# A change to a kernel

A Trainium2 kernel in raw Bass for eight cores. Each change is traced through the code before it is run; then its result is given, and at the end why.

## The inputs

From the reference program:

~~~python
D_MODEL = 1024
BATCH = 1
SEQ = 1024
DEPTH = 1
HEAD_DIM = 64
NSA_HEADS = 8
NSA_KV = 2
SWA_HEADS = 8
SWA_KV = 2
SWA_WINDOW = 128
NSA_CMP_LEN = 32
NSA_CMP_STRIDE = 16
NSA_CMP_HIDDEN = 4 * HEAD_DIM
NSA_SEL_LEN = 64
NSA_TOP_N = 16
NSA_WINDOW = 512
BLOCK_Q = 128
SEL_Q_BLOCK = 64
D_FF = 4 * D_MODEL
LN_EPS = 1e-5
NEG_INF = -1e30
FORCE_SCORE = 1e9
NSA_Q = NSA_HEADS * HEAD_DIM
NSA_KVW = NSA_KV * HEAD_DIM
SWA_Q = SWA_HEADS * HEAD_DIM
SWA_KVW = SWA_KV * HEAD_DIM
IN_SIZES = (NSA_Q, NSA_KVW, NSA_KVW, NSA_KVW, NSA_KVW, NSA_KVW, NSA_KVW, 3 * NSA_HEADS, SWA_Q, SWA_KVW, SWA_KVW, D_MODEL, D_MODEL)
IN_COLS = sum(IN_SIZES)
kernel_name = "nsa_swa_sink_hybrid_deepnorm"
_drawn_inputs = setup_inputs
def setup_inputs(seed: int = 0) -> dict:
    key = jax.random.key(seed)
    ks = jax.random.split(key, 18)
    beta = (8.0 * DEPTH) ** -0.25
    def nrm(k, shape, scale):
        return jax.random.normal(k, shape, jnp.float32) * scale
    return {
        "x": nrm(ks[0], (BATCH, SEQ, D_MODEL), 1.0),
        "w_in": nrm(ks[1], (DEPTH, D_MODEL, IN_COLS), D_MODEL ** -0.5),
        "cmp_pos_k": nrm(ks[2], (DEPTH, NSA_CMP_LEN, HEAD_DIM), 0.02),
        "cmp_w1_k": nrm(ks[3], (DEPTH, NSA_CMP_LEN, HEAD_DIM, NSA_CMP_HIDDEN), (NSA_CMP_LEN * HEAD_DIM) ** -0.5),
        "cmp_w2_k": nrm(ks[4], (DEPTH, NSA_CMP_HIDDEN, HEAD_DIM), NSA_CMP_HIDDEN ** -0.5),
        "cmp_pos_v": nrm(ks[5], (DEPTH, NSA_CMP_LEN, HEAD_DIM), 0.02),
        "cmp_w1_v": nrm(ks[6], (DEPTH, NSA_CMP_LEN, HEAD_DIM, NSA_CMP_HIDDEN), (NSA_CMP_LEN * HEAD_DIM) ** -0.5),
        "cmp_w2_v": nrm(ks[7], (DEPTH, NSA_CMP_HIDDEN, HEAD_DIM), NSA_CMP_HIDDEN ** -0.5),
        "sink_logits": nrm(ks[8], (DEPTH, SWA_HEADS), 0.5),
        "w_branch_a": nrm(ks[9], (DEPTH, NSA_Q, D_MODEL), beta * NSA_Q ** -0.5),
        "w_branch_b": nrm(ks[10], (DEPTH, SWA_Q, D_MODEL), beta * SWA_Q ** -0.5),
        "w_out": nrm(ks[11], (DEPTH, D_MODEL, D_MODEL), beta * D_MODEL ** -0.5),
        "ln1_g": 1.0 + nrm(ks[12], (DEPTH, D_MODEL), 0.02),
        "ln1_b": nrm(ks[13], (DEPTH, D_MODEL), 0.02),
        "w_up": nrm(ks[14], (DEPTH, D_MODEL, D_FF), D_MODEL ** -0.5),
        "w_down": nrm(ks[15], (DEPTH, D_FF, D_MODEL), beta * D_FF ** -0.5),
        "ln2_g": 1.0 + nrm(ks[16], (DEPTH, D_MODEL), 0.02),
        "ln2_b": nrm(ks[17], (DEPTH, D_MODEL), 0.02),
    }
def setup_inputs(seed=0):
    import zlib
    import numpy as np
    out = dict(_drawn_inputs(seed))
    spreads = {}
    factors = {'cmp_pos_k': 8.0,
     'cmp_w1_k': 8.0,
     'cmp_w2_k': 7.933,
     'cmp_pos_v': 8.0,
     'cmp_w1_v': 3.642,
     'sink_logits': 8.0,
     'ln1_g': 2.774,
     'ln2_g': 8.172,
     'ln2_b': 8.219,
     'ln1_b': 6.667}
    for name, (base, spread) in spreads.items():
        noise = np.random.default_rng([zlib.crc32(name.encode()), seed]).standard_normal(out[name].shape)
        drawn = base * np.exp(spread * noise) if base else spread * noise
        out[name] = __import__('jax').numpy.asarray(drawn.astype(out[name].dtype))
    for name, factor in factors.items():
        out[name] = (out[name] * factor).astype(out[name].dtype)
    return out
~~~

## The kernel

This version passes the check below. Parts that the changes do not touch are left out, as marked.

~~~python
from contextlib import ExitStack
import numpy as np
import concourse.bass as bass
from concourse import mybir
F32 = mybir.dt.float32
F32R = mybir.dt.float32r
ALU = mybir.AluOpType
ACT = mybir.ActivationFunctionType
CORES = 8
P = 128
SEQ = 1024
D_MODEL = 1024
HEAD_DIM = 64
HEADS = 8
KV = 2
R = HEADS // KV
CMP_LEN = 32
CMP_STRIDE = 16
CMP_HIDDEN = 4 * HEAD_DIM
# ... lines 20 to 23 left out
MASKED = 2.0 ** 100
ALPHA = 2.0 ** 0.25
BRANCHES = 3
HALF = 512
KT = D_MODEL // P
KB = SEQ // P
OWN = SEQ - P
CB = SEQ // CMP_STRIDE
CT = CMP_LEN * HEAD_DIM // P
# ... lines 33 to 60 left out
UNITS = ([(f"kv{i}", 2, 2 * P) for i in range(KT // 2)] + [("kb", KT, P)]
# ... lines 62 to 69 left out
U = {name: n for n, (name, _, _) in enumerate(UNITS)}
# ... lines 71 to 78 left out
HI_RING = ([(43 + 8 * i, 0, LAST, 0) for i in range(3)] + [(169 + 8 * i, 0, U["q3"], 0) for i in range(2)]
           + [(186, LATE + 2, LAST, LATE)] + [(at, U["up0"], LAST, U["out0"]) for at in (123, 139)])
WHOLE = [n for n, (name, _, _) in enumerate(UNITS) if name.startswith("out")]
SPLIT = [n for n in range(len(UNITS)) if n not in WHOLE]
def ring(places, members):
    slots, before, uses, holder, count = {}, {}, {}, {}, {}
# ... lines 85 to 88 left out
        before[n] = holder.get(slot)
        uses[n] = count.get(slot, 0)
        holder[slot] = n
        count[slot] = uses[n] + 1
# ... lines 93 to 96 left out
HI_SLOT, HI_BEFORE, _ = ring(HI_RING, SPLIT)
def attention_units():
    units, seg, block = [], 0, 0
    for kind, g in (("swa", 0), ("swa", 1), ("slc", 0), ("wc", 0), ("slc", 1), ("wc", 1)):
# ... lines 101 to 119 left out
HIDDEN_PIECES = 4 * 4
# ... lines 121 to 127 left out
def attention_order():
    keys = [sum(n for _, _, n, _ in u["row"]) for u, _ in PARTS]
    work = {"project_kw": [6.4], "project_ks": [5.2] * 2,
            "scores": [0.08 * (len(u["row"]) - 1) + 2 * (n + 64 * (len(u["row"]) - 1)) / 2400 for (u, _), n in zip(PARTS, keys)], "maxima": [0.1 * len(u["row"]) + n / 960 for (u, _), n in zip(PARTS, keys)],
            "exp": [0.28 * len(u["row"]) + n / 1200 for (u, _), n in zip(PARTS, keys)], "sums": [0.07] * len(PARTS),
            "scale": [0.18 * len(u["row"]) + n / 1000 for (u, _), n in zip(PARTS, keys)],
            "turn": [0.43] * BLOCKS, "high": [0.48] * BLOCKS, "low": [0.6] * BLOCKS, "weigh": [0.43] * BLOCKS,
# ... lines 135 to 148 stand in the diff
    eager = {"split_high": -0.3, "split_low": -0.3, "piece": -0.1, "branch_b": -0.1, "branch_a": -0.1,
             "project_kw": -0.2, "project_ks": -0.2}
    engine_of = {kind: engine for engine, kinds in engines.items() for kind in kinds}
# ... lines 152 to 161 left out
    def split(n, half):
        return {"split_low": sum(part <= (n, half) for part in BESIDE)}
    def needs(kind, n):
        if kind in ("scores", "maxima", "exp", "sums", "scale"):
# ... lines 166 to 171 left out
        if kind in ("turn", "high", "low", "weigh"):
# ... lines 173 to 178 left out
        return {"project_kw": lambda: {"piece": HIDDEN_PIECES, **split(U["kw"], 1)},
                "project_ks": lambda: {"project_kw": 1, **split(U["ks"], 1)},
                "out_part": lambda: {"weigh": STEP_END[n] + 1, "out": n}, "out": lambda: {"out_part": n + 1},
                "o_high": lambda: {"out": n + 1}, "o_low": lambda: {"o_high": n + 1},
# ... lines 183 to 189 stand in the diff
                "cmp_low": lambda: {"cmp_high": 1},
                "piece": lambda: {"project_ks": 2 * (gate >= 0), **split(PIECE_UNITS[n // 4], n % 4 // 2),
                                  "hidden_out": gate >= 0, "gate_out": max(0, gate) // KT},
# ... lines 193 to 202 left out
    while any(len(ends[kind]) < len(work[kind]) for kind in work):
        ready = []
        for engine, kinds in engines.items():
# ... lines 206 to 211 left out
        _, _, engine, kind, n, start = min(ready)
        free[engine] = start + work[kind][n]
        ends[kind].append(free[engine])
# ... lines 215 to 221 stand in the diff
        return nc.alloc_sbuf_tensor_at(name, shape, dt, offset=base + int(at * 1024))
    def sem(name):
        return ctx.enter_context(nc.semaphore(name))
    ident = sb("ident", 0, [P, P])
# ... lines 226 to 231 left out
    pos_t = sb("pos_t", 0.75, [P, 2, CT])
# ... lines 233 to 265 left out
    k_hi, k_lo = ({"swa": sb(f"k_{part}_swa", KEYS["swa"][0] + 2 * i, [P, KV, SWA_KEYS], F32R)} for i, part in enumerate(("hi", "lo")))
    k_wc = {k: sb(f"k_wc{i}", KEYS["win"][0] + 5.5 * i, [P, KV, WIN_KEYS + CB], F32R) for i, k in enumerate(("hi", "lo"))}
    for k, part in ((k_hi, "hi"), (k_lo, "lo")):
# ... lines 269 to 272 left out
    VALUE_KINDS = [1 + (b >= WIN0 // P) + (b >= SWA0 // P) for b in range(KB)]
    TURNED_TOKENS = P * VALUE_KINDS.count(1)
# ... lines 275 to 283 stand in the diff
    g_u = sb("g_u", 161, [P, 2 * CMP_HIDDEN])
    g_out = sb("g_out", 163, [P, 2 * CMP_HIDDEN])
# ... lines 286 to 306 left out
    ps = ctx.enter_context(nc.psum_tensor("ps", [P, 8, HALF], F32))
    def wide(bank):
        return ps[:, bank:bank + 2, :].rearrange("p a b -> p (a b)")
    KC_BANK, VC_BANK, KB_BANK, Q_BANK, HIDDEN_BANK = 0, 2, 4, (5, 6), 7
    QT_BANK = {"swa": 4, "nsa": 7}
    GT_BANK, CMP_BANK, KW_BANK, KS_BANK = 4, 4, 2, 5
    IDLE_BANK = 7
    VT_BANK = 0
    VALUES = [((3,), 5), ((4,), 6), ((0, 1, 2), 1), ((5,), 2), ((6,), 0), ((7,), 1)]
    TURNED_GROUP = [blocks[0] for blocks, _ in VALUES].index(0)
    Y_BANK, MT_BANK = (0, 2), 4
# ... lines 318 to 322 left out
    unit_done = sem("unit_done")
    x_loaded = [sem(f"x_loaded{part}") for part in range(len(X_PARTS))]
    idle_ready = sem("idle_ready")
    xh_ready = sem("xh_ready")
    xl_ready = sem("xl_ready")
    own_copied = sem("own_copied")
# ... lines 329 to 336 stand in the diff
    key_in = sem("key_in")
    sink_neg_ready = sem("sink_neg_ready")
    seen_ready = sem("seen_ready")
    distance_step = sem("distance_step")
    t_slc_ready = sem("t_slc_ready")
    t_swa_ready = sem("t_swa_ready")
# ... lines 343 to 349 stand in the diff
    k_hi_ready = {what: sem(f"k_hi_ready_{what}") for what in KEYS}
    k_lo_ready = {what: sem(f"k_lo_ready_{what}") for what in KEYS}
    q_copied = [sem(f"q_copied_{m}") for m in MIXERS]
# ... lines 353 to 358 stand in the diff
    gelu_ready = sem("gelu_ready")
    g_turn_done = sem("g_turn_done")
# ... lines 361 to 415 left out
    def unit(buffers, slots, n):
        _, tiles, cols = UNITS[n]
# ... lines 418 to 420 left out
        return buffers[slots[n]][:, 0:tiles * cols].rearrange("p (t c) -> p t c", t=tiles)
    def raw_of(n):
        return unit(w_raw, RAW_SLOT, n)
# ... lines 424 to 430 stand in the diff
        return unit(w_lo, RAW_SLOT, n)
    def probs(u):
        return {"swa": p_swa[u["g"]], "slc": p_slc, "wc": p_wc}[u["kind"]]
# ... lines 434 to 448 left out
    def value_block(u, i):
        what, b, _ = u["blocks"][i]
# ... lines 451 to 457 left out
    def keys_in(keys, what, rows, g, half):
        if what == "slc":
            return keys[what][rows, g, half, :]
        part = keys[what][rows, g, :]
# ... lines 462 to 464 left out
    def halves_of(n):
        tiles = UNITS[n][1] if n < U["up0"] else 4
        return slice(0, tiles // 2), slice(tiles // 2, tiles)
    def value_slots(group):
        blocks, bank = VALUES[group]
        first, end = V_SLOT[blocks[0]], V_SLOT[blocks[-1] + 1]
# ... lines 471 to 475 left out
    def _(sp):
        def load_unit(n):
# ... lines 478 to 487 left out
            elif n > INPUT_READ:
                sp.wait_ge(unit_done, INPUT_READ + 1)
# ... lines 490 to 492 left out
        for part, (k, cols) in enumerate(X_PARTS):
            if part == 0 or (k % 2 == 0 and k > 0):
                load_unit(U["kv0"] + k // 2)
            sp.dma_start(x_raw[:, k, cols], x_t[k][:, cols]).then_inc(x_loaded[part], 16)
# ... lines 497 to 499 left out
        for i in range(4):
            sp.dma_start(ln_rows[:, 2 * i:2 * i + 2, :],
                         ln[i].partition_broadcast(P).rearrange("p (h c) -> p h c", c=HALF)).then_inc(ln_in[i // 2], 16)
# ... lines 503 to 505 left out
        sp.dma_start(xres[:, :], x_own).then_inc(xres_in, 16)
        for n in range(U["up0"], len(UNITS)):
            load_unit(n)
        for part, cols in enumerate(SUM_PARTS):
            sp.wait_ge(shifted, len(QUARTERS) + part + 1)
            sp.dma_start(out[:, cols], final[:, cols]).then_inc(stored, 16)
# ... lines 512 to 529 stand in the diff
        pool.wait_ge(q_turned, 2)
        pool.dma_start(t_slc[:, :], key_token.partition_broadcast(P)).then_inc(key_in, 16)
        pool.wait_ge(query_in, 16)
        pool.wait_ge(key_in, 16)
        pool.tensor_scalar(t_slc[:, :], t_slc[:, :], query[:, :], -1.0, ALU.subtract, ALU.mult).then_inc(distance_step, 1)
        pool.wait_ge(distance_step, 1)
        pool.affine_select(out=t_slc[:, :], in_=t_slc[:, :], pattern=[[-1, SEQ]], compare_op=ALU.is_ge,
                           fill=MASKED, base=OWN, channel_multiplier=1).then_inc(t_slc_ready, 1)
        pool.wait_ge(t_slc_ready, 1)
        pool.affine_select(out=t_swa[:, :], in_=t_slc[:, SWA0:SEQ], pattern=[[1, SWA_KEYS]], compare_op=ALU.is_gt,
                           fill=MASKED, base=0, channel_multiplier=-1).then_inc(t_swa_ready, 1)
        pool.wait_ge(absent_blocks, 1)
        pool.affine_select(out=t_cmp[:, :], in_=t_cmp[:, :], pattern=[[-CMP_STRIDE, CB]], compare_op=ALU.is_ge,
                           fill=MASKED, base=OWN - (CMP_LEN - 1), channel_multiplier=1).then_inc(t_cmp_ready, 1)
        pool.wait_ge(unit_done, U["cmp_w1_3"] + 1)
# ... lines 545 to 547 left out
        pool.affine_select(out=t_win[:, :], in_=t_slc[:, WIN0:SEQ], pattern=[[1, WIN_KEYS]], compare_op=ALU.is_gt,
                           fill=MASKED, base=0, channel_multiplier=-1).then_inc(t_win_ready, 1)
# ... lines 550 to 560 left out
        for _, n in ORDER["pool"]:
            scale(*PARTS[n])
    @block.scalar
    def _(act):
        def split(n):
            for half in range(2):
                split_half(n, half)
        def split_half(n, half):
            act.wait_ge(w_loaded[RAW_SLOT[n]], 16 * (RAW_USE[n] + 1))
            done_before = HI_RING[HI_SLOT[n]][3]
            if HI_BEFORE[n] is not None:
                act.wait_ge(unit_done, HI_BEFORE[n] + 1)
            elif done_before:
                act.wait_ge(unit_done, done_before)
            tiles = halves_of(n)[half]
            act.activation(hi_of(n)[:, tiles], unit(w_raw, RAW_SLOT, n)[:, tiles], ACT.Copy).then_inc(w_hi_ready, 1)
        def keys_high(what, bank, copies=range(2 * KV), half=0):
            for copy in copies:
                g, to = divmod(copy, 2)
                rows = slice(g * HEAD_DIM, (g + 1) * HEAD_DIM)
                act.activation(keys_in(k_hi, what, slice(to * HEAD_DIM, (to + 1) * HEAD_DIM), g, half),
                               keys_out(what, bank, rows), ACT.Copy).then_inc(k_hi_ready[what], 1)
        def queries_high(m):
            act.wait_ge(q_turned, MIXERS.index(m) + 1)
            for head in range(HEADS):
                rows = slice((head % 2) * HEAD_DIM, (head % 2 + 1) * HEAD_DIM)
                act.activation(q_st[m][rows, head, :], ps[rows, QT_BANK[m], (head // 2) * P:(head // 2 + 1) * P],
                               ACT.Copy, scale=query_scale(m, head)).then_inc(q_hi_ready, 1)
        def values_high(group):
            if group < len(VALUES) - 1:
                act.wait_ge(v_done, group + 1)
            else:
                act.wait_ge(unit_done, U["v1"] + 1)
# ... lines 594 to 617 stand in the diff
        queries_high("swa")
# ... lines 619 to 632 stand in the diff
            act.activation(g_u[:, :], g_t[:, :], ACT.Tanh, scale=float(GELU_IN)).then_inc(tanh_done, 1)
        def gelu_turned():
            act.wait_ge(g_turn_done, 1)
            act.activation(g_turned[:, :, :, :], ps[:, GT_BANK, :].rearrange("p (a b c) -> p a b c", a=2, b=2),
                           ACT.Copy).then_inc(g_turned_ready, 1)
        def compressed_high():
            act.wait_ge(cmp_done, 1)
            act.activation(k_hi["cmp"][:, :, :], ps[:, CMP_BANK, 0:KV * CB].rearrange("p (g c) -> p g c", g=KV),
                           ACT.Copy).then_inc(cmp_hi_ready, 1)
            act.activation(v_cmp[:, :, 0:HEAD_DIM], cmp_values, ACT.Copy).then_inc(cmp_hi_ready, 1)
# ... lines 643 to 651 left out
        def turned_high(t, u, i):
            rows = CB if u["blocks"][i][0] == "cmp" else P
# ... lines 654 to 656 left out
            act.activation(pt_hi[t % PT_RING][0:rows, :, :],
                           ps[0:rows, T_BANKS[t % 2], :].rearrange("p (r q) -> p r q", r=R),
                           ACT.Copy).then_inc(pt_hi_ready, 1)
# ... lines 660 to 665 left out
        def output_high(step):
            u = CLOSING[STEP_END[step]]
            tiles = slice(2 * u["g"], 2 * u["g"] + 2)
# ... lines 669 to 675 left out
        for kind, n in ORDER["act"]:
# ... lines 677 to 686 left out
            elif kind == "ks_high":
# ... lines 688 to 690 left out
                else:
                    act.wait_ge(unit_done, U["ks"] + 1)
                keys_high("slc", KS_BANK + half, [copy], half)
            elif kind == "kw_high":
                act.wait_ge(unit_done, U["kw"] + 1)
# ... lines 696 to 698 left out
                act.activation(warm[:, :], eps[:, :], ACT.Exp).then_inc(exp_warm, 1)
            elif kind == "sigmoid":
# ... lines 701 to 706 stand in the diff
                gelu_tanh()
            elif kind == "gelu_turned":
# ... lines 709 to 715 left out
        for half in range(2):
            act.wait_ge(merged_turned, half + 1)
            act.activation(turned[:, half * HT:(half + 1) * HT, :],
                           ps[:, MT_BANK + half, :].rearrange("p (t q) -> p t q", t=HT), ACT.Copy).then_inc(mt_ready, 1)
# ... lines 720 to 725 left out
        for q in range(len(QUARTERS)):
            act.wait_ge(h_turned, q + 1)
            act.activation(turned_hi[:, q * QT:(q + 1) * QT, :],
                           ps[:, HT_BANK[q], 0:QUARTER].rearrange("p (t q) -> p t q", t=QT), ACT.Copy).then_inc(ht_hi_ready, 1)
# ... lines 730 to 762 left out
    def _(dve):
        def split(n):
            for half in range(2):
                split_half(n, half)
        def split_half(n, half):
            dve.wait_ge(w_hi_ready, low_parts(n, half))
            tiles = halves_of(n)[half]
            dve.tensor_tensor(lo_of(n)[:, tiles], unit(w_raw, RAW_SLOT, n)[:, tiles], hi_of(n)[:, tiles],
                              ALU.subtract).then_inc(w_lo_ready, 1)
        def keys_low(what, bank, copies=range(2 * KV), half=0):
            dve.wait_ge(k_hi_ready[what], 2 * KV * (half + 1))
            for copy in copies:
                g, to = divmod(copy, 2)
                rows = slice(g * HEAD_DIM, (g + 1) * HEAD_DIM)
                dve.tensor_tensor(keys_in(k_lo, what, slice(to * HEAD_DIM, (to + 1) * HEAD_DIM), g, half),
                                  keys_out(what, bank, rows), keys_in(k_hi, what, rows, g, half),
                                  ALU.subtract).then_inc(k_lo_ready[what], 1)
        def queries_low(m):
            dve.wait_ge(q_hi_ready, HEADS * (MIXERS.index(m) + 1))
            for head in range(HEADS):
                rows = slice((head % 2) * HEAD_DIM, (head % 2 + 1) * HEAD_DIM)
                other = slice((1 - head % 2) * HEAD_DIM, (2 - head % 2) * HEAD_DIM)
                dve.scalar_tensor_tensor(out=q_st[m][other, head, :],
                                         in0=ps[rows, QT_BANK[m], (head // 2) * P:(head // 2 + 1) * P],
                                         scalar=query_scale(m, head), in1=q_st[m][rows, head, :],
                                         op0=ALU.mult, op1=ALU.subtract).then_inc(q_lo_ready, 1)
        def values_low(group):
            dve.wait_ge(v_hi_ready, group + 1)
# ... lines 791 to 836 stand in the diff
                          ALU.is_ge, ALU.mult).then_inc(absent_blocks, 1)
        dve.wait_ge(seen_ready, 1)
        dve.wait_ge(gate_ready, 1)
        cmp_gates = gate[:, :].rearrange("p (h b) -> p h b", b=BRANCHES)[:, :, 0]
        dve.tensor_scalar(cmp_gates, cmp_gates, seen[:, :], None, ALU.mult).then_inc(gate_fixed, 1)
        def gelu_cube():
            dve.wait_ge(hidden_copied, 1)
            dve.tensor_tensor(g_t[:, :], g_in[:, :], g_in[:, :], ALU.mult).then_inc(gelu_step, 1)
            dve.wait_ge(gelu_step, 1)
            dve.tensor_scalar(g_t[:, :], g_t[:, :], 0.044715, 1.0, ALU.mult, ALU.add).then_inc(gelu_step, 1)
            dve.wait_ge(gelu_step, 2)
            dve.tensor_tensor(g_t[:, :], g_t[:, :], g_in[:, :], ALU.mult).then_inc(gelu_step, 1)
        def gelu_end():
            dve.wait_ge(tanh_done, 1)
            dve.tensor_scalar(g_u[:, :], g_u[:, :], 1.0, 0.5, ALU.add, ALU.mult).then_inc(gelu_step, 1)
            dve.wait_ge(gelu_step, 4)
            dve.tensor_tensor(g_out[:, :], g_u[:, :], g_in[:, :], ALU.mult).then_inc(gelu_ready, 1)
        def compressed_low():
            dve.wait_ge(cmp_hi_ready, 2)
            dve.tensor_tensor(k_lo["cmp"][:, :, :], ps[:, CMP_BANK, 0:KV * CB].rearrange("p (g c) -> p g c", g=KV),
                              k_hi["cmp"][:, :, :], ALU.subtract).then_inc(cmp_lo_ready, 1)
            dve.tensor_tensor(v_cmp[:, :, HEAD_DIM:2 * HEAD_DIM], cmp_values, v_cmp[:, :, 0:HEAD_DIM],
                              ALU.subtract).then_inc(cmp_lo_ready, 1)
        TABLE = {"swa": (t_swa, t_swa_ready), "slc": (t_slc, t_slc_ready), "win": (t_win, t_win_ready),
                 "cmp": (t_cmp, t_cmp_ready)}
        def maxima(u, r):
            if TURNED_BEFORE[u["number"]]:
                dve.wait_ge(probs_turned, TURNED_BEFORE[u["number"]])
            elif u["kind"] == "swa":
                dve.wait_ge(unit_done, U["cmp_w1_3"] + 1)
            else:
                dve.wait_ge(unit_done, INPUT_READ + 1)
# ... lines 869 to 887 left out
        def turned_low(t, u, i):
            rows = CB if u["blocks"][i][0] == "cmp" else P
# ... lines 890 to 901 left out
        def output_low(step):
            u = CLOSING[STEP_END[step]]
            m, tiles = u["mixer"], slice(2 * u["g"], 2 * u["g"] + 2)
# ... lines 905 to 907 left out
        for kind, n in ORDER["dve"]:
# ... lines 909 to 937 left out
        for half, cols in enumerate(halves):
# ... lines 939 to 986 left out
        for q, cols in enumerate(QUARTERS):
# ... lines 988 to 1017 left out
    def _(pe):
        def product(outs, stat_hi, stat_lo, moving_hi, moving_lo, first, last):
            for n, (stat, moving) in enumerate(((stat_hi, moving_hi), (stat_hi, moving_lo), (stat_lo, moving_hi))):
                for to, columns in zip(outs, range(len(outs))):
                    done = pe.matmul(to, stat, moving[columns], start=first and n == 0, stop=last and n == 2)
            return done
# ... lines 1024 to 1036 left out
        def stay_warm(count):
            for _ in range(count):
                pe.matmul(ps[:, IDLE_BANK, :], idle[:, 0:P], idle[:, :], start=True, stop=True)
        pe.wait_ge(idle_ready, 1)
        stay_warm(11)
        for part, (k, cols) in enumerate(X_PARTS):
            n, t = U["kv0"] + k // 2, k % 2
            edges = [slice(c, c + HALF) for c in range(cols.start, cols.stop, HALF)]
            for kind, bank in enumerate((KC_BANK, VC_BANK)):
                columns = slice(kind * P, (kind + 1) * P)
                outs = [ps[:, bank + c.start // HALF, :] for c in edges]
                for hi_w, hi_x in ((True, True), (False, True), (True, False)):
                    if kind == 0 and hi_x:
                        if hi_w:
                            pe.wait_ge(w_hi_ready, 2 * n + t + 1)
                            pe.wait_ge(xh_ready, part + 1)
                        else:
                            weights_ready(n, t)
                    elif kind == 0:
                        pe.wait_ge(xl_ready, part + 1)
                    for to, c in zip(outs, edges):
                        done = pe.matmul(to, (hi_of if hi_w else lo_of)(n)[:, t, columns], (xh if hi_x else xl)[:, k, c],
                                         start=k == 0 and hi_w and hi_x, stop=k == KT - 1 and not hi_x)
# ... lines 1060 to 1066 stand in the diff
            for t in range(KT // 2):
                weights_ready(n, t)
# ... lines 1069 to 1071 left out
            done.then_inc(unit_done, 1)
        def turn_queries(m):
            side = MIXERS.index(m)
            pe.wait_ge(q_copied[side], 1)
# ... lines 1076 to 1083 stand in the diff
            done = product([ps[:, VT_BANK, 0:TURNED_TOKENS]], hi_of(n)[:, t, 0:P], lo_of(n)[:, t, 0:P],
                           [xh[:, k, 0:TURNED_TOKENS]], [xl[:, k, 0:TURNED_TOKENS]], k == 0, k == KT - 1)
        done.then_inc(vt_done, 1)
        for group, (blocks, bank) in enumerate(VALUES):
# ... lines 1088 to 1094 stand in the diff
                pe.wait_ge(vt_copied, 1)
                for b in blocks:
# ... lines 1097 to 1103 left out
            for k in range(KT):
# ... lines 1105 to 1107 left out
                if b == KB - 1 and t == KT // 2 - 1:
                    done.then_inc(unit_done, 1)
            if b < KB - 1:
                done.then_inc(v_done, 1)
            if group == 0:
                pe.wait_ge(k_lo_ready["swa"], 2 * KV)
                turn_queries("swa")
        def project_window_keys():
            pe.wait_ge(v_lo_ready, TURNED_GROUP + 2)
            project_keys(U["kw"], [ps[:, KW_BANK + half, 0:WIN_KEYS // 2] for half in range(2)], WIN0,
                         WIN_KEYS // 2).then_inc(unit_done, 1)
# ... lines 1119 to 1124 stand in the diff
                for f in range(2):
                    at = (2 * kind + f) * P
                    done = pe.transpose(ps[:, GT_BANK, at:at + P], g_out[:, at:at + P], ident[:, :])
            done.then_inc(g_turn_done, 1)
        def compress():
# ... lines 1130 to 1138 left out
        def scores(u, r):
# ... lines 1140 to 1170 left out
        def turn_probs(t, u, i):
            what, _, at = u["blocks"][i]
            rows = CB if what == "cmp" else P
# ... lines 1174 to 1183 left out
        def weigh_values(t):
            u, i = ALL_BLOCKS[t]
            rows = CB if u["blocks"][i][0] == "cmp" else P
            pe.wait_ge(pt_lo_ready, t + 1)
            first = u["opens"] and i == 0
# ... lines 1189 to 1197 left out
        def piece_of_unit(piece):
            n, quarter = PIECE_UNITS[piece // 4], piece % 4
            tiles = UNITS[n][1] // 4
            return n, range(quarter * tiles, (quarter + 1) * tiles)
        def hidden_piece(piece):
            n, tiles = piece_of_unit(piece)
            i = n - U["cmp_w1_0"]
# ... lines 1205 to 1216 stand in the diff
            c, k = divmod(piece - HIDDEN_PIECES, KT)
            n, (t,) = piece_of_unit(piece)
            if c == 0 and k == 0:
                pe.wait_ge(hidden_copied, 1)
# ... lines 1221 to 1226 left out
            if t == KT // 2 - 1:
                done.then_inc(unit_done, 1)
        def branch_product(m, half, k):
# ... lines 1230 to 1238 left out
            if half == 1 and t == 1:
                done.then_inc(unit_done, 1)
            elif half == 0 and k == HEADS // 2 - 1:
                done.then_inc(y_half_done, 1)
        for kind, n in ORDER["pe"]:
# ... lines 1244 to 1248 left out
                weigh_values(n)
            elif kind == "project_kw":
# ... lines 1251 to 1256 stand in the diff
                compress()
            elif kind == "branch_b":
# ... lines 1259 to 1330 left out
        for _ in range(5):
# ... lines 1332 to 1381 left out
def weight_units(w_in, cmp_w1_k, cmp_w1_v, w_branch_a, w_branch_b, w_out, w_up, w_down):
    def tiles(w, row0, count, col0, cols):
        part = w[row0:row0 + count * P, col0:col0 + cols]
        return np.ascontiguousarray(part.reshape(count, P, cols).transpose(1, 0, 2))
# ... lines 1386 to 1390 left out
    w1 = [w.reshape(CMP_LEN * HEAD_DIM, CMP_HIDDEN) for w in (cmp_w1_k, cmp_w1_v)]
    sources = {"q": (queries, 2), "v": (values, 2), "gate": (gates, 2), "up": (w_up, 2)}
    found = []
    for name, count, cols in UNITS:
        if name in single:
            found.append(tiles(w_in, 0, count, single[name], cols))
            continue
# ... lines 1398 to 1404 stand in the diff
            found.append(tiles(w_in, i * count * P, count, COL_KC, cols))
        elif kind in ("out", "down"):
# ... lines 1407 to 1411 left out
def kernel(x, w_in, cmp_pos_k, cmp_w1_k, cmp_w2_k, cmp_pos_v, cmp_w1_v, cmp_w2_v, sink_logits,
# ... lines 1413 to 1416 left out
    shared = {f"w_{name}": array for (name, _, _), array in zip(UNITS, units)}
    w2 = np.concatenate([cmp_w2_k[0], cmp_w2_k[0], cmp_w2_v[0]], axis=1)
# ... lines 1419 to 1424 stand in the diff
    for core in range(CORES):
        own = slice(core * P, (core + 1) * P)
# ... lines 1427 to 1435 left out
    nc = bacc.Bacc("TRN2", target_bir_lowering=False, num_devices=1)
# ... lines 1437 to 1442 stand in the diff
~~~

## The check

Each version is built for the chip and then run in the instruction-level simulator with its race detector on. The run must end, and the outputs must be finite and agree with the reference within bounds. A version can fail by a data race, a semaphore race, a deadlock, NaN or inf, wrong values, a read of memory that it has not written, or a refusal by the build. The simulator fills memory that was never written with NaN and refuses most reads of bytes that still belong to an earlier tile.

## Change 1, to the kernel above

~~~diff
--- before.py
+++ after.py
@@ -135,14 +135,14 @@
             "out_part": [0.48] * len(STEP_END), "out": [0.7] * len(STEP_END),
             "o_high": [0.27] * len(STEP_END), "o_low": [0.34] * len(STEP_END),
             "ks_high": [0.48] * 4 * KV, "ks_low": [0.6] * 4 * KV, "kw_high": [1.3], "kw_low": [1.6],
-            "hidden_out": [0.48], "gelu_cube": [1.7], "gelu_tanh": [0.5], "gelu_end": [1.1], "gelu_turn": [0.43], "exp_table": [1.4], "sigmoid": [2.3, 0.95],
+            "shared_out": [0.6], "shared_add": [0.86], "hidden_out": [0.6], "gelu_cube": [1.7], "gelu_tanh": [0.5], "gelu_end": [1.1], "gelu_turn": [0.43], "exp_table": [1.4], "sigmoid": [2.3, 0.95],
             "gelu_turned": [0.48], "compress": [0.9], "cmp_high": [0.32], "cmp_low": [0.4],
             "piece": [0.64] * PIECES, "gate_out": [0.48] * 4,
             "split_high": [UNITS[n][1] * UNITS[n][2] / 2150 for n, _ in BESIDE],
             "split_low": [UNITS[n][1] * UNITS[n][2] / 1800 for n, _ in BESIDE],
             "branch_b": [0.64] * HEADS, "branch_a": [0.64] * FIRST_A}
-    engines = {"pe": ("project_kw", "project_ks", "gelu_turn", "compress", "turn", "weigh", "scores", "piece", "branch_b", "branch_a"),
-               "act": ("out_part", "o_high", "hidden_out", "gelu_tanh", "gelu_turned", "cmp_high", "ks_high", "kw_high",
+    engines = {"pe": ("project_kw", "project_ks", "shared_add", "gelu_turn", "compress", "turn", "weigh", "scores", "piece", "branch_b", "branch_a"),
+               "act": ("out_part", "o_high", "shared_out", "hidden_out", "gelu_tanh", "gelu_turned", "cmp_high", "ks_high", "kw_high",
                        "high", "exp", "gate_out", "exp_table", "sigmoid", "split_high"),
                "dve": ("out", "o_low", "gelu_cube", "gelu_end", "cmp_low", "kw_low", "low", "sums", "maxima", "ks_low",
                        "split_low"), "pool": ("scale",)}
@@ -183,7 +183,8 @@
                 "ks_high": lambda: {"project_ks": n // (2 * KV) + 1},
                 "ks_low": lambda: {"ks_high": 2 * KV * (n // (2 * KV) + 1)},
                 "kw_high": lambda: {"project_kw": 1}, "kw_low": lambda: {"kw_high": 1},
-                "hidden_out": lambda: {"piece": HIDDEN_PIECES}, "gelu_cube": lambda: {"hidden_out": 1},
+                "shared_out": lambda: {"piece": HIDDEN_PIECES}, "shared_add": lambda: {"shared_out": 1},
+                "hidden_out": lambda: {"shared_add": 1}, "gelu_cube": lambda: {"hidden_out": 1},
                 "gelu_tanh": lambda: {"gelu_cube": 1}, "gelu_end": lambda: {"gelu_tanh": 1},
                 "gelu_turn": lambda: {"gelu_end": 1}, "gelu_turned": lambda: {"gelu_turn": 1},
                 "compress": lambda: {"gelu_turned": 1}, "cmp_high": lambda: {"compress": 1},
@@ -215,7 +216,7 @@
         order[engine].append((kind, n))
     return order
 ORDER = attention_order()
-def layer(nc, x_t, x_own, key_token, query_token, weights, cmp_w2, cmp_pos, sinks, ln, out):
+def layer(nc, x_t, x_own, key_token, query_token, weights, cmp_w2, cmp_pos, first_pos, sinks, ln, out):
     ctx = ExitStack()
     base = 16512
     def sb(name, at, shape, dt=F32):
@@ -275,9 +276,10 @@
     V_SLOT = [KV * sum(VALUE_KINDS[:b]) for b in range(KB + 1)]
     v_all = sb("v_all", 169, [P, V_SLOT[KB], 2 * HEAD_DIM], F32R)
     v_cmp = sb("v_cmp", 185, [CB, KV, 2 * HEAD_DIM], F32R)
-    cx_raw = [sb(f"cx_raw{i}", 131 + 8 * i, [P, CT, KV * CB]) for i in range(2)]
-    cx_lo = [sb(f"cx_lo{i}", 131 + 8 * i, [P, CT, KV * CB], F32R) for i in range(2)]
-    cx_hi = [sb(f"cx_hi{i}", 147 + 8 * i, [P, CT, KV * CB], F32R) for i in range(2)]
+    pos_rows = sb("pos_rows", 145, [CMP_STRIDE, 2, P])
+    pos_step = sb("pos_step", 146, [P, 2, CT // 2])
+    cx_lo = [sb(f"cx_lo{i}", 131 + 4.5 * i, [P, CT // 2, KV * CB + 1], F32R) for i in range(2)]
+    cx_hi = [sb(f"cx_hi{i}", 147 + 4.5 * i, [P, CT // 2, KV * CB + 1], F32R) for i in range(2)]
     vt_rows = sb("vt_rows", 163, [P, TURNED_TOKENS])
     g_in = sb("g_in", 157, [P, 2 * CMP_HIDDEN])
     g_t = sb("g_t", 159, [P, 2 * CMP_HIDDEN])
@@ -329,8 +331,11 @@
     ident_step = sem("ident_step")
     ident_ready = sem("ident_ready")
     eps_ready = sem("eps_ready")
-    edge_ready = sem("edge_ready")
     pos_in = sem("pos_in")
+    pos_rows_in = sem("pos_rows_in")
+    pos_step_ready = sem("pos_step_ready")
+    pos_step_hi_ready = sem("pos_step_hi_ready")
+    pos_step_lo_ready = sem("pos_step_lo_ready")
     w2_in = sem("w2_in")
     sinks_in = sem("sinks_in")
     query_in = sem("query_in")
@@ -343,7 +348,6 @@
     t_win_ready = sem("t_win_ready")
     absent_blocks = sem("absent_blocks")
     t_cmp_ready = sem("t_cmp_ready")
-    cx_ready = sem("cx_ready")
     cx_hi_ready = sem("cx_hi_ready")
     cx_lo_ready = sem("cx_lo_ready")
     selected_half_done = sem("selected_half_done")
@@ -353,6 +357,8 @@
     q_turned = sem("q_turned")
     q_hi_ready = sem("q_hi_ready")
     q_lo_ready = sem("q_lo_ready")
+    shared_copied = sem("shared_copied")
+    shared_added = sem("shared_added")
     hidden_copied = sem("hidden_copied")
     gelu_step = sem("gelu_step")
     tanh_done = sem("tanh_done")
@@ -424,7 +430,9 @@
     def block_tokens(kind, g, parity):
         rows = wide((KC_BANK, VC_BANK)[kind])[g * HEAD_DIM:(g + 1) * HEAD_DIM, :]
         return bass.AP(tensor=rows.tensor, offset=rows.offset + parity,
-                       ap=[list(rows.ap[0]), [2, CT], [CMP_STRIDE, CB - 1]])
+                       ap=[list(rows.ap[0]), [2, CT // 2], [CMP_STRIDE, CB]])
+    def block_columns(cx, kind, g, parity):
+        return cx[kind][parity * HEAD_DIM:(parity + 1) * HEAD_DIM, :, g * CB:(g + 1) * CB]
     def hi_of(n):
         return unit(w_hi, HI_SLOT, n)
     def lo_of(n):
@@ -512,18 +520,15 @@
         sp.wait_ge(stored, 16 * len(SUM_PARTS))
     @block.gpsimd
     def _(pool):
+        pool.memset(ident[:, :], 0.0).then_inc(ident_step, 1)
+        pool.wait_ge(ident_step, 1)
+        pool.affine_select(out=ident[:, :], in_=ident[:, :], pattern=[[-1, P]], compare_op=ALU.not_equal,
+                           fill=1.0, base=0, channel_multiplier=1).then_inc(ident_ready, 1)
         pool.dma_start(pos_t[:, :, :], cmp_pos).then_inc(pos_in, 16)
         pool.dma_start(w2[:, :, :], cmp_w2).then_inc(w2_in, 16)
         pool.dma_start(sink_row[:, :], sinks.partition_broadcast(P)).then_inc(sinks_in, 16)
         pool.dma_start(query[:, :], query_token).then_inc(query_in, 16)
-        pool.memset(ident[:, :], 0.0).then_inc(ident_step, 1)
-        pool.wait_ge(ident_step, 1)
-        pool.affine_select(out=ident[:, :], in_=ident[:, :], pattern=[[-1, P]], compare_op=ALU.not_equal,
-                           fill=1.0, base=0, channel_multiplier=1).then_inc(ident_ready, 1)
         pool.memset(eps[:, :], LN_EPS).then_inc(eps_ready, 1)
-        for kind in range(2):
-            blocks = cx_raw[kind][:, :, :].rearrange("p t (g c) -> p t g c", g=KV)
-            pool.memset(blocks[:, :, :, CB - 1:CB], 0.0).then_inc(edge_ready, 1)
         pool.wait_ge(xl_ready, len(X_PARTS))
         pool.tensor_copy(xoh[:, :, :], xh[:, :, OWN:SEQ]).then_inc(own_copied, 1)
         pool.tensor_copy(xol[:, :, :], xl[:, :, OWN:SEQ]).then_inc(own_copied, 1)
@@ -594,24 +599,34 @@
             slots, found = value_slots(group)
             act.activation(v_all[:, slots, 0:HEAD_DIM], found, ACT.Copy).then_inc(v_hi_ready, 1)
         def blocks_high(kind):
-            act.wait_ge(cx_ready, 2 * KV * (kind + 1))
-            act.activation(cx_hi[kind][:, :, :], cx_raw[kind][:, :, :], ACT.Copy).then_inc(cx_hi_ready, 1)
+            act.wait_ge(unit_done, U["kb"])
+            for g in range(KV):
+                for parity in range(2):
+                    act.activation(block_columns(cx_hi, kind, g, parity), block_tokens(kind, g, parity),
+                                   ACT.Copy).then_inc(cx_hi_ready, 1)
+        act.dma_start(pos_rows[:, :, :], first_pos).then_inc(pos_rows_in, 16)
         for part, (k, cols) in enumerate(X_PARTS):
             if part == 0 or (k % 2 == 0 and k > 0):
                 split(U["kv0"] + k // 2)
             act.wait_ge(x_loaded[part], 16)
             act.activation(xh[:, k, cols], x_raw[:, k, cols], ACT.Copy).then_inc(xh_ready, 1)
-        for name in ("kb", "q0", "q1", "q2", "q3"):
+        act.wait_ge(pos_step_ready, 1)
+        for kind in range(2):
+            act.activation(cx_hi[kind][:, :, KV * CB], pos_step[:, kind, :], ACT.Copy).then_inc(pos_step_hi_ready, 1)
+        for name in ("kb", "q0", "q1"):
             split(U[name])
+        blocks_high(0)
+        split(U["q2"])
         act.wait_ge(unit_done, U["kb"] + 1)
         keys_high("swa", KB_BANK)
+        split(U["q3"])
         split(U["v0"])
+        blocks_high(1)
         act.wait_ge(unit_done, U["q1"] + 1)
         act.activation(q_rows[:, 0, :], ps[:, Q_BANK[0], :], ACT.Copy).then_inc(q_copied[0], 1)
         split(U["v1"])
         act.wait_ge(unit_done, U["q3"] + 1)
         act.activation(q_rows[:, 1, :], ps[:, Q_BANK[1], :], ACT.Copy).then_inc(q_copied[1], 1)
-        blocks_high(0)
         split(U["cmp_w1_0"])
         act.wait_ge(vt_done, 1)
         act.activation(vt_rows[:, :], ps[:, VT_BANK, 0:TURNED_TOKENS], ACT.Copy).then_inc(vt_copied, 1)
@@ -619,14 +634,15 @@
         for group in range(len(VALUES)):
             if group == 3:
                 queries_high("nsa")
-            if group == 1:
-                blocks_high(1)
             if group == len(VALUES) - 1:
                 act.wait_ge(unit_done, U["v1"] + 1)
                 act.activation(gate[:, :], ps[:, VALUES[group][1], 3 * KVW:VALUE_COLS], ACT.Sigmoid).then_inc(gate_ready, 1)
             values_high(group)
+        def shared_out():
+            act.wait_ge(unit_done, U["cmp_w1_3"] + 1)
+            act.activation(g_in[:, :], ps[:, HIDDEN_BANK, :], ACT.Copy).then_inc(shared_copied, 1)
         def hidden_out():
-            act.wait_ge(unit_done, U["cmp_w1_3"] + 1)
+            act.wait_ge(shared_added, 1)
             act.activation(g_in[:, :], ps[:, HIDDEN_BANK, :], ACT.Copy).then_inc(hidden_copied, 1)
         def gelu_tanh():
             act.wait_ge(gelu_step, 3)
@@ -701,6 +717,8 @@
                 act.wait_ge(gate_copied, 2 * n + 2)
                 cols = slice(n * D_MODEL, (n + 1) * D_MODEL)
                 act.activation(sig[:, cols], sig[:, cols], ACT.Sigmoid).then_inc(sig_ready, 1)
+            elif kind == "shared_out":
+                shared_out()
             elif kind == "hidden_out":
                 hidden_out()
             elif kind == "gelu_tanh":
@@ -791,46 +809,44 @@
             slots, found = value_slots(group)
             dve.tensor_tensor(v_all[:, slots, HEAD_DIM:2 * HEAD_DIM], found, v_all[:, slots, 0:HEAD_DIM],
                               ALU.subtract).then_inc(v_lo_ready, 1)
-        def blocks(kind):
-            dve.wait_ge(pos_in, 16)
-            dve.wait_ge(edge_ready, kind + 1)
+        def blocks_low(kind):
             for g in range(KV):
                 for parity in range(2):
-                    rows = slice(parity * HEAD_DIM, (parity + 1) * HEAD_DIM)
-                    dve.tensor_tensor(cx_raw[kind][rows, :, g * CB:(g + 1) * CB - 1], block_tokens(kind, g, parity),
-                                      pos_t[rows, kind, :].unsqueeze(2).to_broadcast([HEAD_DIM, CT, CB - 1]),
-                                      ALU.add).then_inc(cx_ready, 1)
-        def blocks_low(kind):
-            dve.wait_ge(cx_hi_ready, kind + 1)
-            dve.tensor_tensor(cx_lo[kind][:, :, :], cx_raw[kind][:, :, :], cx_hi[kind][:, :, :],
-                              ALU.subtract).then_inc(cx_lo_ready, 1)
+                    dve.wait_ge(cx_hi_ready, 2 * KV * kind + 2 * g + parity + 1)
+                    dve.tensor_tensor(block_columns(cx_lo, kind, g, parity), block_tokens(kind, g, parity),
+                                      block_columns(cx_hi, kind, g, parity), ALU.subtract).then_inc(cx_lo_ready, 1)
         dve.memset(idle[:, :], 0.0).then_inc(idle_ready, 1)
         for part, (k, cols) in enumerate(X_PARTS):
             if part == 0 or (k % 2 == 0 and k > 0):
                 split(U["kv0"] + k // 2)
             dve.wait_ge(xh_ready, part + 1)
             dve.tensor_tensor(xl[:, k, cols], x_raw[:, k, cols], xh[:, k, cols], ALU.subtract).then_inc(xl_ready, 1)
+        dve.wait_ge(pos_in, 16)
+        dve.tensor_tensor(pos_step[:, :, :], pos_t[:, :, CT // 2:CT], pos_t[:, :, 0:CT // 2],
+                          ALU.subtract).then_inc(pos_step_ready, 1)
         split(U["kb"])
+        for kind in range(2):
+            dve.wait_ge(pos_step_hi_ready, kind + 1)
+            dve.tensor_tensor(cx_lo[kind][:, :, KV * CB], pos_step[:, kind, :], cx_hi[kind][:, :, KV * CB],
+                              ALU.subtract).then_inc(pos_step_lo_ready, 1)
         dve.wait_ge(sinks_in, 16)
         dve.tensor_scalar(sink_neg[:, :], sink_row[:, :], -1.0, None, ALU.mult).then_inc(sink_neg_ready, 1)
         dve.wait_ge(query_in, 16)
         dve.tensor_scalar(seen[:, :], query[:, :], float(CMP_LEN - 1), None, ALU.is_ge).then_inc(seen_ready, 1)
-        for name in ("q0", "q1", "q2", "q3"):
+        for name in ("q0", "q1"):
             split(U[name])
-        dve.wait_ge(unit_done, U["kb"])
-        blocks(0)
+        blocks_low(0)
+        split(U["q2"])
+        keys_low("swa", KB_BANK)
+        split(U["q3"])
         split(U["v0"])
-        keys_low("swa", KB_BANK)
+        blocks_low(1)
         split(U["v1"])
-        blocks(1)
-        blocks_low(0)
         split(U["cmp_w1_0"])
         queries_low("swa")
         for group in range(len(VALUES)):
             if group == 3:
                 queries_low("nsa")
-            if group == 1:
-                blocks_low(1)
             values_low(group)
         dve.wait_ge(t_slc_ready, 1)
         dve.tensor_scalar(t_cmp[:, :], t_slc[:, :].rearrange("p (c t) -> p c t", t=CMP_STRIDE)[:, :, 0], MASKED / 2, MASKED,
@@ -1060,7 +1076,13 @@
             if t == 1:
                 done.then_inc(unit_done, 1)
             if part < 2:
-                stay_warm(6)
+                if part == 0:
+                    pe.wait_ge(ident_ready, 1)
+                    pe.wait_ge(pos_rows_in, 16)
+                for kind, bank in enumerate((KC_BANK, VC_BANK)):
+                    pe.matmul(ps[:, bank + part, :].rearrange("p (b l) -> p b l", l=CMP_STRIDE), pos_rows[:, kind, :],
+                              ident[0:CMP_STRIDE, 0:CMP_STRIDE].unsqueeze(1).to_broadcast(
+                                  [CMP_STRIDE, HALF // CMP_STRIDE, CMP_STRIDE]), start=False, stop=False)
         project_keys(U["kb"], [ps[:, KB_BANK, 0:SWA_KEYS]], SWA0, SWA_KEYS).then_inc(unit_done, 1)
         for i in range(4):
             n = U["q0"] + i
@@ -1076,8 +1098,7 @@
             for j in range(HT):
                 done = pe.transpose(ps[:, QT_BANK[m], j * P:(j + 1) * P], q_rows[:, side, j * P:(j + 1) * P], ident[:, :])
             done.then_inc(q_turned, 1)
-        pe.wait_ge(ident_ready, 1)
-        pe.wait_ge(cx_ready, 2 * KV)
+        pe.wait_ge(cx_lo_ready, 2 * KV)
         for k in range(KT):
             n, t = U["v0"] + k // (KT // 2), k % (KT // 2)
             weights_ready(n, t)
@@ -1088,7 +1109,7 @@
             if group < 2:
                 pe.wait_ge(q_copied[group], 1)
             elif group == TURNED_GROUP + 1:
-                pe.wait_ge(cx_ready, 2 * 2 * KV)
+                pe.wait_ge(cx_lo_ready, 2 * 2 * KV)
             elif group == TURNED_GROUP + 3:
                 pe.wait_ge(v_lo_ready, TURNED_GROUP + 1)
             if group == TURNED_GROUP:
@@ -1119,6 +1140,10 @@
         def project_selected_keys(half):
             done = project_keys(U["ks"], [ps[:, KS_BANK + half, :]], half * HALF, HALF)
             done.then_inc(unit_done if half else selected_half_done, 1)
+        def add_shared():
+            pe.wait_ge(shared_copied, 1)
+            pe.matmul(ps[:, HIDDEN_BANK, :], ident[:, P - 1:P].to_broadcast([P, P]), g_in[:, :], start=False,
+                      stop=True).then_inc(shared_added, 1)
         def turn_gelu():
             pe.wait_ge(gelu_ready, 1)
             for kind in range(2):
@@ -1205,12 +1230,15 @@
             kind = i // 2
             if piece == 0:
                 pe.wait_ge(q_lo_ready, 2 * HEADS)
-            pe.wait_ge(cx_lo_ready, kind + 1)
+            pe.wait_ge(cx_lo_ready, 2 * KV * (kind + 1))
+            pe.wait_ge(pos_step_lo_ready, kind + 1)
+            first, rows = (1, P) if i % 2 == 0 else (0, P - 1)
             for tt in tiles:
                 weights_ready(n, tt)
-                t = (i % 2) * CT // 2 + tt
-                done = product([ps[:, HIDDEN_BANK, kind * CMP_HIDDEN:(kind + 1) * CMP_HIDDEN]], cx_hi[kind][:, t, :],
-                               cx_lo[kind][:, t, :], [hi_of(n)[:, tt, :]], [lo_of(n)[:, tt, :]], t == 0, t == CT - 1)
+                done = product([ps[0:rows, HIDDEN_BANK, kind * CMP_HIDDEN:(kind + 1) * CMP_HIDDEN]],
+                               cx_hi[kind][:, tt, first:first + rows], cx_lo[kind][:, tt, first:first + rows],
+                               [hi_of(n)[:, tt, :]], [lo_of(n)[:, tt, :]], i % 2 == 0 and tt == 0,
+                               i % 2 == 1 and tt == CT // 2 - 1)
                 if tt == UNITS[n][1] - 1:
                     done.then_inc(unit_done, 1)
         def gate_piece(piece):
@@ -1251,6 +1279,8 @@
                 project_window_keys()
             elif kind == "project_ks":
                 project_selected_keys(n)
+            elif kind == "shared_add":
+                add_shared()
             elif kind == "gelu_turn":
                 turn_gelu()
             elif kind == "compress":
@@ -1398,7 +1428,7 @@
         kind = name.rstrip("0123456789")
         i = int(name[len(kind):])
         if kind == "cmp_w1_":
-            found.append(tiles(w1[i // 2], (i % 2) * count * P, count, 0, cols))
+            found.append(tiles(w1[i // 2], (1 - i % 2) * count * P, count, 0, cols))
         elif kind == "branch":
             found.append(tiles((w_branch_b, w_branch_a)[i // 2], (i % 2) * count * P, count, 0, cols))
         elif kind == "kv":
@@ -1419,6 +1449,8 @@
     shared["cmp_w2"] = np.ascontiguousarray(w2.reshape(2, P, 3 * HEAD_DIM).transpose(1, 0, 2))
     pos = np.stack([cmp_pos_k[0], cmp_pos_v[0]])
     shared["cmp_pos"] = np.ascontiguousarray(pos.reshape(2, CT, P).transpose(2, 0, 1))
+    rows = pos[:, 0:CMP_STRIDE, :].transpose(1, 0, 2)
+    shared["first_pos"] = np.ascontiguousarray(np.concatenate([rows] * KV, axis=2))
     shared["sinks"] = np.ascontiguousarray(sink_logits[0])
     shared["ln"] = np.ascontiguousarray(np.stack([ln1_g[0], ln1_b[0], ln2_g[0], ln2_b[0]]))
     in_maps = []
@@ -1437,6 +1469,6 @@
     aps = {name: nc.dram_tensor(name, a.shape, F32, kind="ExternalInput").ap() for name, a in in_maps[0].items()}
     out = nc.dram_tensor("out", (P, D_MODEL), F32, kind="ExternalOutput").ap()
     layer(nc, aps["x_t"], aps["x_own"], aps["key_token"], aps["query_token"],
-          [aps[f"w_{name}"] for name, _, _ in UNITS], aps["cmp_w2"], aps["cmp_pos"], aps["sinks"], aps["ln"], out)
+          [aps[f"w_{name}"] for name, _, _ in UNITS], aps["cmp_w2"], aps["cmp_pos"], aps["first_pos"], aps["sinks"], aps["ln"], out)
     results = run_bass_kernel_spmd(nc, in_maps, core_ids=list(range(CORES))).results
     return np.concatenate([results[core]["out"] for core in range(CORES)], axis=0).reshape(1, SEQ, D_MODEL)
~~~

### Trace

1. Hunks in order.
- Scheduler: adds `shared_out` (act) and `shared_add` (pe), chained piece 16 -> shared_out -> shared_add -> hidden_out.
- `layer` gains `first_pos`.
- SBUF: `cx_raw` goes; `pos_rows` at 145, `pos_step` at 146, `cx_lo` at 131 and 135.5, `cx_hi` at 147 and 151.5, each [128, 8, 129].
- Semaphores: `edge_ready` and `cx_ready` go; `pos_rows_in`, three `pos_step_*`, `shared_copied` and `shared_added` come.
- `block_tokens`: counts 8 and 64. `block_columns` is new.
- Pool: ident moves first, edge memsets go.
- Act: `pos_rows` DMA, `pos_step` high column, `blocks_high` reads PSUM, splits reordered, `shared_out`.
- Dve: `pos_step`, `blocks_low` reads PSUM, `blocks` goes.
- PE: position matmuls into KC and VC banks replace `stay_warm(6)`; waits move to `cx_lo_ready`; `add_shared`; `hidden_piece` uses shifted columns and 127 or 128 rows.
- Host: halves of `cmp_w1` are swapped; `first_pos` is built.

2. Space. One `cx` buffer is 8*129*4 = 4128 bytes, 4.03 KiB. `cx_lo` covers 131 to 135.03 and 135.5 to 139.53; `cx_hi` covers 147 to 151.03 and 151.5 to 155.53. `pos_rows` takes 1024 bytes per partition (145 to 146), `pos_step` 64 bytes. No overlap among them or with `g_in` at 157. The high ring slot at 139 serves units from `up0` on, after `out0`. Other tenants of 147 to 156 before `q3` are in left-out lines and cannot be judged.

3. Position matmul. `pos_rows[:, kind, :]` is [16, 128] stationary and the moving operand is identity [16, 32, 16] with a zero step. The output at column 16b+l, row m, is pos_rows[l, kind, m], which is pos[l][m mod 64] by `np.concatenate([rows] * KV, axis=2)`. PE waits `ident_ready` and `pos_rows_in` first. With `start=False` it adds where bits are set. The target `bank + part` matches if part 0 and part 1 are the two halves of k=0; `X_PARTS` is left out. Each of these banks holds a single output region, opened at k=0 and extended to k=7, so there is no other group to disturb it.

4. Token indices. The largest index in `block_tokens` is parity 1 + 2*7 + 16*63 = 1023, the last column of the two banks. The destination `[64, 8, 64]` matches. Column 128 is written by the `pos_step` copy. So all 129 columns have a writer in both cx buffers, and PE waits `cx_lo_ready` 4 or 8 and `pos_step_lo_ready` 1 or 2. The removed edge memset leaves no unwritten column.

5. Semaphore counts. `blocks_high(0)` raises `cx_hi_ready` to 4 and (1) to 8; dve waits 1..4, then 5..8. `cx_lo_ready` reaches 4 before the PE writes VT_BANK 0 (`2 * KV`), and 8 before group 3, which writes bank 2. Group 2 uses bank 1, covered by the first. No old bank is overwritten early.

6. Can the reordered streams deadlock? Act: q0, q1, blocks 0, q2, kb keys, q3, v0, blocks 1, q copy. Dve has the same order for its low parts. `blocks_high` needs `unit_done` at `U["kb"]`, the kv units only. Dve computes `pos_step` after its last `xl` and act needs it after its last `xh`, which does not depend on it. `pos_step_hi_ready` precedes the kb high split on act, and dve splits kb low first; dve waits for the kb high split, which act issues without waiting on dve again. No cycle among printed waits.

7. Do act and dve meet in a bank? Dve starts (g=0, parity=0) at `cx_hi_ready` 1 while act may be reading (g=0, parity=1): both touch banks 0-1, partitions 0-63. The Trainium skill's PSUM page counts two engines reading one bank and quadrant together as a collision. The passing code's `keys_low` and `queries_low` wait for all high copies first; this new wait does not. Both accesses are reads, so the data itself has no hazard. Whether the detector reports read against read is not shown. This stays open as a possible B.

8. Arithmetic of the hidden layer. For even i the stationary columns are 1..128 with the second half of W1 (host `1 - i % 2`). Row c gets block c+1 times that half, and row 127 gets `pos_step` times it. For odd i, columns 0..126 go to rows 0..126 with the first half. Row 63 mixes heads, but compressed block 63 ends at token 1039, and `t_cmp` masks it for every query. Row 127 keeps only the shared term. So the scheme needs g_in[127, :] added to each row.

9. `add_shared`: stationary `ident[:, 127]` broadcast to [128, 128] gives out[m, n] = g_in[127, n] for all m, over 512 columns of bank 7. `shared_copied` orders it after act's read, and `shared_added` orders act's next read after it. The sum relies on `start=False` finding every written bit set. Are they?

10. Walk bank 7's bits.
- Piece 0 (i=0, tt=0): `start` true, output rows 0..127, columns 0..255. Bits of the whole bank are cleared, then columns 0..255 set.
- Pieces up to 7 (i=1): `start` false, columns 0..255 accumulate. Kind 0 is complete.
- Piece 8 (i=2, tt=0): the flag `i % 2 == 0 and tt == 0` is true again, output columns 256..511, rows 0..127. The Trainium skill's PSUM page says a starting matmul clears bits over the whole 2 KiB bank in the quadrants it writes, not just its own columns. Bits of columns 0..255 are now clear in all four quadrants; the data stays.
- Pieces 9..15: accumulate in columns 256..511 only.
- `add_shared`: `start=False` over columns 0..511. Columns 256..511 add. Columns 0..255 have clear bits, so they are overwritten with g_in[127, 0:256].

Before the change both kinds also started separately, but nothing accumulated onto kind 0 after kind 1 opened, so clearing its bits was harmless. The new matmul is the first to depend on them.

11. Consequence. For kind 0 (compressed keys) every row of `hidden_copied` data equals the shared term. GELU and the second layer then give all compressed keys one and the same vector. Compressed scores depend only on the query, so compressed attention is lost. With `cmp_w1_k` scaled by 8, the true keys differ strongly from row to row. Values stay finite: g_in is all written, and the zero entries of ident multiply finite numbers.

12. Other operand checks. Stationary widths of 127 at column offset 0 and 128 at column offset 1 are 4-byte aligned. Output `ps[0:127]` starts at partition 0. `shared_out` waits for `U["cmp_w1_3"] + 1`, the end of piece 15, and gate pieces wait `hidden_copied` as before.

13. Weighing. The overwrite in step 10 follows from PE program order on every schedule, so wrong finite values are forecast first. Below it stands the act and dve read overlap of step 7, which depends on whether read-read bank conflicts are reported. A pass would need start flags that clear only their own columns, against the stated bank-wide rule.

Verdict before the run: it gives wrong values (chance of passing: 16 in 100).

### Result

The version failed with a data race.

~~~text
PsumBankConflict: PSUM bank conflict (core 0): DVE READ(ps) and the earlier Activation READ(ps) both use PSUM bank 0, partitions 0-31, and nothing orders them: the earlier instruction is Activation instruction #28 and engine DVE is only synchronized with Activation instructions through #27.
Prior Instruction I-475 : ACT Activation out=[dt.float32r@cx_hi0_135_set+66048:[[1032, 64], [129, 8], [1, 64]]] in=[dt.float32@ps_set+1:[[4096, 64], [2, 8], [16, 64]], 0, 1, 0] func=ActivationFunctionType.Copy  update:S[cx_hi_ready]++1
Current Instruction I-1224 : DVE TensorTensor wait:S[cx_hi_ready]>=1 out=[dt.float32r@cx_lo0_133_set:[[1032, 64], [129, 8], [1, 64]]] in=[dt.float32@ps_set:[[4096, 64], [2, 8], [16, 64]], dt.float32r@cx_hi0_135_set:[[1032, 64], [129, 8], [1, 64]]] op=AluOpType.subtract  update:S[cx_lo_ready]++1
~~~

## Trying a fix

Step 7 found this: DVE's `cx_hi_ready` wait for 1 leaves Activation instruction #28, the parity 1 read, unordered on bank 0. DVE must await all four high copies. Step 10's hidden fault is mended too: kind 1's start clears the bits that `add_shared` needs.

~~~diff
--- before.py
+++ after.py
@@ -811,7 +811,7 @@
                               ALU.subtract).then_inc(v_lo_ready, 1)
         def blocks_low(kind):
+            dve.wait_ge(cx_hi_ready, 2 * KV * (kind + 1))
             for g in range(KV):
                 for parity in range(2):
-                    dve.wait_ge(cx_hi_ready, 2 * KV * kind + 2 * g + parity + 1)
                     dve.tensor_tensor(block_columns(cx_lo, kind, g, parity), block_tokens(kind, g, parity),
                                       block_columns(cx_hi, kind, g, parity), ALU.subtract).then_inc(cx_lo_ready, 1)
@@ -1238,5 +1238,5 @@
                 done = product([ps[0:rows, HIDDEN_BANK, kind * CMP_HIDDEN:(kind + 1) * CMP_HIDDEN]],
                                cx_hi[kind][:, tt, first:first + rows], cx_lo[kind][:, tt, first:first + rows],
-                               [hi_of(n)[:, tt, :]], [lo_of(n)[:, tt, :]], i % 2 == 0 and tt == 0,
+                               [hi_of(n)[:, tt, :]], [lo_of(n)[:, tt, :]], i == 0 and tt == 0,
                                i % 2 == 1 and tt == CT // 2 - 1)
                 if tt == UNITS[n][1] - 1:
~~~

The counts 4 and 8 are reached by act without waiting on these subtractions, so no deadlock arises and both reads of a bank are ordered. Piece 0 clears all of bank 7; piece 8 then overwrites clear columns 256..511, and `add_shared` adds everywhere. The risk is a start that clears only its own output columns, which would leave stale bits for kind 1, or a conflict in left-out lines. Chance of passing: 80 in 100.

The patched version stopped with an error in the simulator.

~~~text
RuntimeError: I-2355: start=False matmul into ps outside an open accumulation group in that PSUM bank (none started, already stopped, or the data belongs to another group): missing start=True?
~~~

### A second try, on top of the first

The first fault is gone: the bank conflict no longer shows, but the other half of the first patch fell short. The message refuses `start=False` outside an open group. Piece 7 ends kind 0 with `stop` at i=1, tt=7, so piece 8 with the patched `i == 0` flag joins a stopped group in bank 7. Instruction I-2355 is likely that one. `add_shared`, a line of the change, has the same slip: piece 15 has stopped kind 1 before it adds. Act must read between, so a repair should open a fresh group. `g_in` already holds the whole bank after `shared_out`. An identity product with `start=True` puts it back and sets every bit, then the broadcast product adds row 127 and stops. The two kinds can again start separately, since nothing adds to their old bits.

~~~diff
--- before.py
+++ after.py
@@ -1143,4 +1143,5 @@
         def add_shared():
             pe.wait_ge(shared_copied, 1)
+            pe.matmul(ps[:, HIDDEN_BANK, :], ident[:, :], g_in[:, :], start=True, stop=False)
             pe.matmul(ps[:, HIDDEN_BANK, :], ident[:, P - 1:P].to_broadcast([P, P]), g_in[:, :], start=False,
                       stop=True).then_inc(shared_added, 1)
@@ -1238,5 +1239,5 @@
                 done = product([ps[0:rows, HIDDEN_BANK, kind * CMP_HIDDEN:(kind + 1) * CMP_HIDDEN]],
                                cx_hi[kind][:, tt, first:first + rows], cx_lo[kind][:, tt, first:first + rows],
-                               [hi_of(n)[:, tt, :]], [lo_of(n)[:, tt, :]], i == 0 and tt == 0,
+                               [hi_of(n)[:, tt, :]], [lo_of(n)[:, tt, :]], i % 2 == 0 and tt == 0,
                                i % 2 == 1 and tt == CT // 2 - 1)
                 if tt == UNITS[n][1] - 1:
~~~

`shared_copied` orders the new write to bank 7 after act's read, and `shared_added` still follows both products in PE order, before act reads again and rewrites `g_in`. All 512 columns and 128 rows are in one open group, so the sum is complete for both kinds. Row 127 is doubled as before and stays masked. What remains is a group refusal at the 127-row pieces, or a conflict in left-out lines. Chance of passing: 83 in 100.

The patched version passed the check.

The pass confirms that the bank conflict and the refused group are gone. It does not show that either hunk was needed alone, and nothing ran on a chip. The patch cures both: the shared term stays, for one more product. The single wait gives up the overlap of Activation's later copies with DVE's first subtractions of a kind; a wait for two per `g` would keep part of it, since the `g` halves use different quadrants. The first try's "must await all four" is therefore too strict: the first subtractions need only the two copies of their own `g`. That I-2355 is piece 8 stays a guess.

## Why change 1 failed

The Trainium skill's PSUM page decides the first fault: two engines may not access one bank and 32-partition quadrant together, two reads included. Before the change only DVE read these banks to form the blocks, and Activation then read `cx_raw` in SBUF. With one wait for the whole kind, Activation's next block reads use banks 2-3 while DVE uses 0-1. A chip would be harmed where the reads overlap: by that page they raise `PSUM_COLLISION` and mostly return wrong data (not run here).

The second fault has two rules. By the same page a start clears the written bits of the whole bank in its quadrants, so kind 1's start spoils a later add to kind 0. The simulator further refuses this kernel's `start=False` matmuls once the bank's group has stopped, although on the chip the stop flag changes nothing. Before the change no printed line added to the sums of bank 7 after both kinds were complete.

The trace in hindsight. Step 7 found the exact pair but made light of it: "Both accesses are reads, so the data itself has no hazard." That is false: the page it cites counts reads against reads as collisions and says that colliding readers mostly get wrong data.

Step 13 then ranked it below the overwrite. The missing order stands in the printed wait of 1, whatever the timing, and `blocks_low(0)` runs long before `add_shared`, so this fault is met first.

Steps 9 to 11 hold by that page's bank-wide clearing rule, but no run shows the overwrite. They passed over the `stop` flags: piece 15 stops its group before `add_shared` adds, and the first try's run shows that the simulator refuses such a matmul. Step 13 is therefore false where it forecasts finite wrong values from the overwrite and where it makes a pass turn on column-wise start flags: by that message the simulator would stop with an error at `add_shared`, whatever the bits are. The patched version restores the separate starts and opens a fresh group for the sum, so it depends on no old bit. The bank and count checks in step 5 recount correctly.

To carry over. When a change makes two engines access PSUM with a wait per piece, check that every access of the one to a bank and 32-partition quadrant is ordered before or after the other's accesses there, not only the piece that the other consumes. Two reads count as a conflict. Before adding to a finished bank, check which start last cleared its bits and whether its group has stopped.
